# A change to a kernel

A Trainium2 kernel in Tile. Each change is traced through the code before it is run; then its result is given, and at the end why.

## The inputs

From the reference program:

~~~python
D_MODEL = 2048
BATCH = 1
SEQ = 256
DEPTH = 2
CTX_LEN = 256
GRID_W = 64
CHUNK = 128
EPS = 1e-6
A_HEADS = 4
A_DIM = 128
A_WIDTH = A_HEADS * A_DIM
B_HEADS = 8
B_KV_HEADS = 2
HEAD_DIM = 128
B_GROUP = B_HEADS // B_KV_HEADS
B_WIDTH = B_HEADS * HEAD_DIM
B_KV_WIDTH = B_KV_HEADS * HEAD_DIM
WINDOW = 128
ROPE_THETA = 10000.0
ROPE_FREQS = HEAD_DIM // 4
C_GROUPS = 4
C_DIM = 128
C_WIDTH = C_GROUPS * C_DIM
MIX_WIDTH = A_WIDTH + B_WIDTH + C_WIDTH
SPLIT_SIZES = (A_WIDTH, A_WIDTH, A_WIDTH, B_WIDTH, B_KV_WIDTH, B_KV_WIDTH, B_WIDTH, C_WIDTH, C_WIDTH)
IN_COLS = 3 * A_WIDTH + 2 * B_WIDTH + 2 * B_KV_WIDTH + 2 * C_WIDTH
NEG_INF = -1e30
kernel_name = "hybrid_gmlp_swa_fnet_diffusion_trunk"
_drawn_inputs = setup_inputs
def setup_inputs(seed: int = 0) -> dict:
    key = jax.random.key(seed)
    ks = jax.random.split(key, 20)
    nrm = jax.random.normal
    f32 = jnp.float32
    return {
        "x": nrm(ks[0], (BATCH, SEQ, D_MODEL), f32),
        "c": nrm(ks[1], (BATCH, D_MODEL), f32),
        "ctx": nrm(ks[2], (BATCH, CTX_LEN, D_MODEL), f32),
        "c_ctx": nrm(ks[3], (D_MODEL,), f32),
        "w_mod": nrm(ks[4], (DEPTH, D_MODEL, 3 * D_MODEL), f32) * D_MODEL ** -0.5,
        "b_mod": nrm(ks[5], (DEPTH, 3 * D_MODEL), f32) * 0.01,
        "g_pre": 1.0 + 0.01 * nrm(ks[6], (DEPTH, D_MODEL), f32),
        "g_post": 1.0 + 0.01 * nrm(ks[7], (DEPTH, D_MODEL), f32),
        "w_in": nrm(ks[8], (DEPTH, D_MODEL, IN_COLS), f32) * D_MODEL ** -0.5,
        "w_out": nrm(ks[9], (DEPTH, MIX_WIDTH, D_MODEL), f32) * MIX_WIDTH ** -0.5,
        "g_sgu": 1.0 + 0.01 * nrm(ks[10], (DEPTH, A_WIDTH), f32),
        "w_sgu": nrm(ks[11], (DEPTH, A_HEADS, CHUNK, CHUNK), f32) * CHUNK ** -0.5,
        "b_sgu": nrm(ks[12], (DEPTH, A_HEADS, CHUNK), f32) * 0.01,
        "sink": nrm(ks[13], (DEPTH, B_HEADS), f32) * 0.5,
        "w_fourier": nrm(ks[14], (DEPTH, C_GROUPS, C_DIM, C_DIM), f32) * C_DIM ** -0.5,
        "b_fourier": nrm(ks[15], (DEPTH, C_GROUPS, C_DIM), f32) * 0.01,
    }
def setup_inputs(seed=0):
    import zlib
    import numpy as np
    out = dict(_drawn_inputs(seed))
    spreads = {}
    factors = {'b_mod': 3.051,
     'g_pre': 5.301,
     'g_post': 7.411,
     'g_sgu': 8.0,
     'b_sgu': 8.0,
     'sink': 8.0,
     'b_fourier': 8.0}
    for name, (base, spread) in spreads.items():
        noise = np.random.default_rng([zlib.crc32(name.encode()), seed]).standard_normal(out[name].shape)
        drawn = base * np.exp(spread * noise) if base else spread * noise
        out[name] = __import__('jax').numpy.asarray(drawn.astype(out[name].dtype))
    for name, factor in factors.items():
        out[name] = (out[name] * factor).astype(out[name].dtype)
    return out
~~~

## The kernel

This version passes the check below. Parts that the changes do not touch are left out, as marked.

~~~python
from contextlib import ExitStack
import concourse.bass as bass
import concourse.tile as tile
from concourse import mybir
from concourse._compat import with_exitstack
F32 = mybir.dt.float32
F32R = mybir.dt.float32r
BF16 = mybir.dt.bfloat16
AF = mybir.ActivationFunctionType
ALU = mybir.AluOpType
P = 128
D = 2048
KT = D // P
S = 256
T = 2 * S
EPS = 1e-6
SCALE = 128 ** -0.5
NEG = -1e30
COL = dict(au=0, av=512, ag=1024, q=1536, k=2560, v=2816, bg=3072, cx=4096, cg=4608)
def units():
    u = []
    u += [("av", COL["av"], 512, 4 * i, 4) for i in range(4)]
# ... lines 23 to 33 stand in the diff
UIDX = {}
for _i, _u in enumerate(UNITS):
    UIDX.setdefault(_u[0], []).append(_i)
CONST = [("cos", 256), ("sin", 256), ("ident", 128), ("m0", 128), ("m1", 128), ("cc", 128),
         ("sc", 128), ("ct", 512), ("nst", 512), ("sel", 2), ("selq", 512)]
COFF, _o = {}, 0
for _n, _w in CONST:
    COFF[_n] = (_o, _w)
    _o += _w
NCONST = _o
VEC = [("bmod", 48), ("gpre", 16), ("gpost", 16), ("gsgu", 4), ("bf", 4)]
VOFF, _o = {}, 0
for _n, _w in VEC:
    VOFF[_n] = (_o, _w)
    _o += _w
NVEC = _o
@with_exitstack
def trunk_kernel(ctx: ExitStack, tc: tile.TileContext, xT, xhalf, cT, wmod, win, wout, const, vec,
                 wmat, bs, sink, out):
    nc = tc.nc
    V, A, G, PE, DMA = nc.vector, nc.scalar, nc.gpsimd, nc.tensor, nc.sync
    pool = ctx.enter_context(tc.tile_pool(name="sb", bufs=1))
    psum = ctx.enter_context(tc.tile_pool(name="ps", bufs=1, space=bass.MemoryType.PSUM))
    cnt = [0]
    def sb(shape, dt, tag, bufs=1):
# ... lines 59 to 65 stand in the diff
    def ms_ps(name="ms"):
        cnt[0] += 1
        return psum.tile([P, 512], F32, tag="ms", bufs=2, name=f"ps_{name}_{cnt[0]}")
    ct = sb([P, KT, 2], F32, "ct")
    DMA.dma_start(ct, cT)
    vecs = sb([P, 2, NVEC], F32, "vecs")
    DMA.dma_start(vecs, vec)
    cst = sb([P, NCONST], F32, "cst")
    ones = sb([P, P], F32, "ones")
    V.memset(ones, 1.0)
    mhalf = sb([P, 4], F32, "mhalf")
    V.memset(mhalf, -0.5)
    cs = sb([P, KT, 2], F32, "cs")
    A.activation(cs, ct, AF.Silu)
    cpad = sb([P, KT, 32], F32, "kt0")
    V.memset(cpad, 0.0)
    V.tensor_copy(cpad[:, :, 0:2], cs)
    class low:
        def __init__(self, n):
            self.n = n
        def __enter__(self):
            self.p = tc.cur_priority
            tc.cur_priority = self.p + self.n
        def __exit__(self, *a):
            tc.cur_priority = self.p
    def cc(name):
        o, w = COFF[name]
        return cst[:, o:o + w]
    def vc(l, name):
        o, w = VOFF[name]
        return vecs[:, l, o:o + w]
    ident = cc("ident")
    gs = [sb([P, KT, 2], F32, f"gs{l}") for l in range(2)]
    sh = [sb([P, KT, 2], F32, f"sh{l}") for l in range(2)]
    gg = [sb([P, KT, 2], F32, f"gg{l}") for l in range(2)]
    mraws = [0]
    def mod_cols(l, cb, ps8):
        what, j0 = cb // 4, (cb % 4) * 4
        b = vc(l, "bmod")[:, cb * 4:cb * 4 + 4].unsqueeze(2).to_broadcast([P, 4, 2])
        sl = slice(j0, j0 + 4)
        if what == 0:
            V.tensor_tensor(out=sh[l][:, sl], in0=ps8, in1=b, op=ALU.add)
        else:
            dst = (gs if what == 1 else gg)[l][:, sl]
            g = vc(l, "gpre" if what == 1 else "gpost")[:, sl].unsqueeze(2).to_broadcast([P, 4, 2])
            V.scalar_tensor_tensor(out=dst, in0=ps8, scalar=1.0 if what == 1 else 0.0, in1=b,
                                   op0=ALU.add, op1=ALU.add)
            V.tensor_tensor(out=dst, in0=dst, in1=g, op=ALU.mult)
    def mod_pe(l, cb):
        ps = ms_ps("mod")
        for kg in range(4):
            mraws[0] += 1
            which = mraws[0] % 3
            if which == 0:
                w = sb([P, 4, 512], F32, "mraw", 1)
                DMA.dma_start(w, wmod[l, cb, kg])
                ws = [w[:, kk] for kk in range(4)]
            else:
                ws = []
                for kk in range(4):
                    w = sb([P, 512], F32, f"{'hh' if which == 1 else 'hl'}{12 + kk}")
                    DMA.dma_start(w, wmod[l, cb, kg][:, kk])
                    ws.append(w)
# ... lines 129 to 136 stand in the diff
        mod_cols(l, cb, ps[:, 0:8].rearrange("p (j s) -> p j s", s=2))
    def mod_dve(l, cb, red):
        ns = 1 if (l == 1 and cb >= 8) else 2
        acc = None
        for kg in range(4):
            w = sb([P, 4, 512], F32, "mraw", 1)
            DMA.dma_start(w, wmod[l, cb, kg])
            if acc is None:
                acc = sb([P, 2, 512], F32, "macc", 1)
            for kk in range(4):
                for s in range(ns):
                    c = cs[:, kg * 4 + kk, s:s + 1]
                    if kg == 0 and kk == 0:
                        V.tensor_scalar(out=acc[:, s], in0=w[:, kk], scalar1=c, scalar2=None, op0=ALU.mult)
                    else:
                        V.scalar_tensor_tensor(out=acc[:, s], in0=w[:, kk], scalar=c, in1=acc[:, s],
                                               op0=ALU.mult, op1=ALU.add)
            if kg < 3:
                yield
        for s in range(ns):
            t = w2k([P, 512])
            V.transpose(t, acc[:, s])
            V.tensor_reduce(out=red[:, s], in_=t.rearrange("p (b j) -> p b j", j=32),
                            axis=mybir.AxisListType.X, op=ALU.add)
        if ns == 1:
            V.tensor_copy(red[:, 1], red[:, 0])
        yield
    def mod_four(l, cbs):
        red = sb([P, 4, 2, 16], F32, "red", 1)
        for i, cb in enumerate(cbs):
            yield from mod_dve(l, cb, red[:, i])
        ps = ms_ps("modc")
        for q in range(4):
            PE.matmul(ps[:, 0:32], cc("selq")[:, q * P:(q + 1) * P],
                      red.rearrange("p c s (j q) -> p c s j q", q=4)[:, :, :, :, q], start=q == 0, stop=q == 3)
        for i, cb in enumerate(cbs):
            mod_cols(l, cb, ps[:, 8 * i:8 * i + 8].rearrange("p (s j) -> p j s", s=2))
    def mod_rest():
        yield from mod_four(0, range(8, 12))
        yield from mod_four(1, range(4, 8))
        yield from mod_four(1, range(0, 4))
        yield from mod_four(1, range(8, 12))
    mods = mod_rest()
    def mod_step(n=1, lag=150):
# ... lines 181 to 216 stand in the diff
    yo = [None] * KT
    hh = [None] * KT
    hl = [None] * KT
    def new_h(k):
        hh[k] = sb([P, T], F32R, f"hh{k}")
        hl[k] = sb([P, T], F32R, f"hl{k}")
    def make_h(l, k, rb, streams):
        t = w2k([P, T])
        for s in streams:
            sl = slice(s * S, (s + 1) * S)
            rsl = slice((s - streams[0]) * S, (s - streams[0] + 1) * S)
            V.scalar_tensor_tensor(out=t[:, sl], in0=yo[k][:, sl], scalar=gs[l][:, k, s:s + 1],
                                   in1=rb[:, rsl], op0=ALU.mult, op1=ALU.mult)
        for s in streams:
            sl = slice(s * S, (s + 1) * S)
            A.activation(hh[k][:, sl], t[:, sl], AF.Identity, bias=sh[l][:, k, s:s + 1])
        for s in streams:
            sl = slice(s * S, (s + 1) * S)
            V.scalar_tensor_tensor(out=hl[k][:, sl], in0=t[:, sl], scalar=sh[l][:, k, s:s + 1],
                                   in1=hh[k][:, sl].bitcast(F32), op0=ALU.add, op1=ALU.subtract)
    def add_sq(acc, src, sl, first):
        if first:
            A.activation(acc[:, sl], src, AF.Square)
        else:
            q = w2k([P, T])
# ... lines 242 to 254 stand in the diff
        n = S if last else T
        nt = n // P
# ... lines 257 to 263 stand in the diff
        skb = sb([P, 8], F32, "skb")
# ... lines 265 to 331 stand in the diff
                for j in range(2):
# ... lines 333 to 345 stand in the diff
                b = a ^ 1
                A.copy(rot[32 * a:32 * a + 32], ps[32 * b:32 * b + 32, 0:S])
# ... lines 348 to 380 stand in the diff
                PE.matmul(s, q[:, b * P:(b + 1) * P], kt[g], start=True, stop=False)
                PE.matmul(s[:, (1 - b) * P:(2 - b) * P], ident, cc(f"m{b}"), start=False, stop=True)
                sc.append((s, T))
                V.tensor_reduce(out=mx[:, b:b + 1], in_=s, axis=mybir.AxisListType.X, op=ALU.max)
            if not last:
                s = mm_ps("scc")
                for b in range(2):
                    PE.matmul(s[:, b * S:(b + 1) * S], q[:, S + b * P:S + (b + 1) * P], kt[g][:, CTX],
                              start=True, stop=True)
                sc.append((s, S))
                V.tensor_reduce(out=mx[:, 2:4], in_=s.rearrange("p (b k) -> p b k", k=S),
                                axis=mybir.AxisListType.X, op=ALU.max)
            nm = sb([P, 4], F32, "nm", 2)
            V.tensor_scalar(out=nm[:, :nt], in0=mx[:, :nt], scalar1=-SCALE, scalar2=nskb[:, h:h + 1],
                            op0=ALU.mult, op1=ALU.min)
# ... lines 396 to 545 stand in the diff
    t, d = np.arange(S), np.arange(P)
    freqs = (f(10000.0) ** (-np.arange(32, dtype=f) / f(32))).astype(f)
    pos = np.stack([t // 64, t % 64]).astype(f)
    ang = (pos[:, :, None] * freqs).astype(f)
    axis, half, fr = d // 64, (d // 32) % 2, d % 32
    a = ang[axis, :, fr]
    cos, sin = np.cos(a), np.sin(a) * np.where(half == 0, -1.0, 1.0)[:, None]
    i, j = np.arange(P)[:, None], np.arange(P)[None, :]
    m0 = np.where(j <= i, 0.0, NEG)
    m1 = np.where(i <= j, 0.0, NEG)
    w = 2 * np.pi * ((i * j) % P) / P
    u = 2 * np.pi * ((t[:, None] * t[None, :]) % S) / S
# ... lines 558 to 562 left out
    tab = dict(cos=cos, sin=sin, ident=np.eye(P), m0=m0, m1=m1, cc=np.cos(w), sc=np.sin(w), ct=ctm, nst=nst,
               sel=sel, selq=selq)
    return np.concatenate([tab[n].astype(f) for n, _ in CONST], 1)
def kernel(x, c, ctx, c_ctx, w_mod, b_mod, g_pre, g_post, w_in, w_out, g_sgu, w_sgu, b_sgu, sink,
# ... lines 567 to 570 left out
    from concourse import mybir as _mybir
    from concourse.bass_utils import run_bass_kernel_spmd as _run
    A = np.ascontiguousarray
# ... lines 574 to 576 left out
    xs = np.stack([x[0].T, ctx[0].T])
    arrays = {
        "xT": A(np.concatenate([xs[0], xs[1]], 1).reshape(KT, P, T)),
        "xhalf": A(xs.reshape(2, 2, 8, P, S).transpose(0, 1, 3, 2, 4)),
        "cT": A(np.stack([c[0], c_ctx]).reshape(2, KT, P).transpose(2, 1, 0)),
        "wmod": A(w_mod.reshape(2, 4, 4, P, 12, 512).transpose(0, 4, 1, 3, 2, 5)),
        "win": A(np.stack([np.stack([
            w_in[l, k0 * P:(k0 + kn) * P, c0:c0 + w].reshape(kn, P, w).transpose(1, 0, 2).reshape(P, 2048)
            for _, c0, w, k0, kn in UNITS]) for l in range(2)])),
        "wout": A(w_out.reshape(2, KT, P, KT, P)[:, [0, 1, 2, 3, 12, 13, 14, 15, 4, 5, 6, 7, 8, 9, 10, 11]]
                  .transpose(0, 3, 2, 1, 4).reshape(2, KT, P, 2048)),
        "const": A(_consts()),
        "vec": A(np.concatenate([b_mod.reshape(2, 48, P), g_pre.reshape(2, 16, P), g_post.reshape(2, 16, P),
                                 g_sgu.reshape(2, 4, P), b_fourier], 1).transpose(2, 0, 1)),
        "wmat": A(np.stack([w_sgu.transpose(0, 3, 1, 2), w_fourier.transpose(0, 2, 1, 3)], 1)),
        "bs": A(b_sgu),
        "sink": A(sink),
# ... lines 594 to 596 left out
    for name, a in arrays.items():
        ins[f"in_{name}_dram"] = a
        args.append(nc.dram_tensor(f"in_{name}_dram", a.shape, _mybir.dt.from_np(a.dtype), kind="ExternalInput").ap())
    args.append(nc.dram_tensor("out_0_dram", (KT, P, S), _mybir.dt.from_np(np.dtype("float32")),
# ... lines 601 to 605 left out
    return np.ascontiguousarray(got.reshape(D, S).T)[None]
~~~

## The check

Each version is built for the chip and then run in the instruction-level simulator with its race detector on. The run must end, and the outputs must be finite and agree with the reference within bounds. A version can fail by a data race, a semaphore race, a deadlock, NaN or inf, wrong values, a read of memory that it has not written, or a refusal by the build. The simulator fills memory that was never written with NaN and refuses most reads of bytes that still belong to an earlier tile. Tile gives a tile its slot at its first write; tiles of one tag take their slots in the order in which the code first writes them, while other ready work may be reordered; a deadlock over slots is found when the kernel is built.

## Change 1, to the kernel above

~~~diff
--- before.py
+++ after.py
@@ -23,11 +23,11 @@
     u += [("au01", COL["au"], 256, 8 * i, 8) for i in range(2)]
     u += [(f"au{h}", COL["au"] + 128 * h, 128, 0, 16) for h in (2, 3)]
     u += [(f"cx{h}", COL["cx"] + 128 * h, 128, 0, 16) for h in range(4)]
+    u += [(f"ag{h}", COL["ag"] + 128 * h, 128, 0, 16) for h in range(4)]
+    u += [(f"cg{h}", COL["cg"] + 128 * h, 128, 0, 16) for h in range(4)]
     u += [(f"k{h}", COL["k"] + 128 * h, 128, 0, 16) for h in range(2)]
     u += [("v", COL["v"], 256, 8 * i, 8) for i in range(2)]
     u += [(f"q{h}", COL["q"] + 128 * h, 128, 0, 16) for h in range(8)]
-    u += [(f"ag{h}", COL["ag"] + 128 * h, 128, 0, 16) for h in range(4)]
-    u += [(f"cg{h}", COL["cg"] + 128 * h, 128, 0, 16) for h in range(4)]
     u += [(f"bg{h}", COL["bg"] + 128 * h, 128, 0, 16) for h in range(8)]
     return u
 UNITS = units()
@@ -59,7 +59,7 @@
         cnt[0] += 1
         return pool.tile(shape, dt, tag=tag, bufs=bufs, name=f"{tag}_{cnt[0]}")
     def w2k(shape, dt=F32):
-        return sb(shape, dt, "w2k", 9)
+        return sb(shape, dt, "w2k", 8)
     def mm_ps(name="mm"):
         cnt[0] += 1
         return psum.tile([P, 512], F32, tag="mm", bufs=6, name=f"ps_{name}_{cnt[0]}")
@@ -129,8 +129,11 @@
             for kk in range(4):
                 PE.matmul(ps[32 * kk:32 * kk + 32], cpad[:, kg * 4 + kk], ws[kk], start=kg == 0,
                           stop=kg == 3, tile_position=(0, 32 * kk))
+            if kg < 3:
+                yield
         r = w2k([P, 512])
         V.tensor_copy(r, ps)
+        yield
         ps = ms_ps("modc")
         for j in range(4):
             PE.matmul(ps[:, 2 * j:2 * j + 2], r[:, j * P:(j + 1) * P], cc("sel"), start=True, stop=True)
@@ -181,36 +184,81 @@
         with low(lag):
             for _ in range(n):
                 next(mods, None)
-    def load_w(src, shape):
-        raw = sb([P, 2048], F32, "raw", 2)
-        DMA.dma_start(raw, src)
-        parts = []
-        for i in range(2):
-            r = raw[:, i * 1024:(i + 1) * 1024]
-            hi = sb([P, 1024], F32R, "whi", 3)
+    class Later:
+        def __init__(self):
+            self.now, self.tasks = 0.0, []
+        def add(self, gen, delay=0.0):
+            self.tasks.append([self.now + delay, gen])
+        def step(self, t):
+            d = next(t[1], None)
+            if d is None:
+                self.tasks.remove(t)
+            else:
+                t[0] = max(t[0], self.now) + d
+        def tick(self, dt):
+            self.now += dt
+            for t in list(self.tasks):
+                if t[0] <= self.now:
+                    self.step(t)
+        def flush(self):
+            while self.tasks:
+                self.step(min(self.tasks, key=lambda t: t[0]))
+    later = Later()
+    class Stream:
+        AHEAD = 3
+        def __init__(self):
+            self.src, self.raws, self.out, self.pos, self.stop = [], {}, [], 0, 0
+            for l in range(2):
+                def half(name, i, h):
+                    return (win[l, UIDX[name][i]], (l, UIDX[name][i]), h)
+                for i in range(2):
+                    self.src += [half("av", 2 * i, 0), half("au01", i, 0), half("av", 2 * i, 1),
+                                 half("av", 2 * i + 1, 0), half("au01", i, 1), half("av", 2 * i + 1, 1)]
+                for i, u in enumerate(UNITS):
+                    if u[0] not in ("av", "au01"):
+                        self.src += [(win[l, i], (l, i), 0), (win[l, i], (l, i), 1)]
+                for j in range(KT):
+                    self.src += [(wout[l, j], (l, "o", j), 0), (wout[l, j], (l, "o", j), 1)]
+        def emit(self):
+            src, key, h = self.src[len(self.out)]
+            if key not in self.raws:
+                raw = sb([P, 2048], F32, "raw", 2)
+                DMA.dma_start(raw, src)
+                self.raws[key] = raw
+            r = self.raws[key][:, h * 1024:(h + 1) * 1024]
+            hi = sb([P, 1024], F32R, "whi", 4)
             A.copy(hi, r)
-            lo = sb([P, 1024], F32R, "wlo", 3)
+            lo = sb([P, 1024], F32R, "wlo", 4)
             V.tensor_tensor(out=lo, in0=r, in1=hi.bitcast(F32), op=ALU.subtract)
-            parts.append((hi, lo))
-        return parts
+            self.out.append((hi, lo))
+        def next(self):
+            while len(self.out) < min(self.pos + 1 + self.AHEAD, self.stop or len(self.src)):
+                self.emit()
+            self.pos += 1
+            return self.out[self.pos - 1]
+    W = Stream()
     def mm3(ps, st, mv, start, stop):
         PE.matmul(ps, st[0], mv[0], start=start, stop=False)
         PE.matmul(ps, st[0], mv[1], start=False, stop=False)
         PE.matmul(ps, st[1], mv[0], start=False, stop=stop)
+    def part(w, c):
+        return w[0][:, c], w[1][:, c]
     def rstd_cols(sums, n, dim):
         t = sb([P, 4], F32, "rs_a", 2)
         V.tensor_scalar(out=t[:, :n], in0=sums, scalar1=1.0 / dim, scalar2=EPS, op0=ALU.mult, op1=ALU.add)
         r = sb([P, 4], F32, "rs_b", 2)
         G.tensor_tensor(out=r[:, :n], in0=t[:, :n], in1=mhalf[:, :n], op=ALU.pow)
         return r
-    def rstd_bcast(acc, n, dim):
-        ps = ms_ps("rs")
-        for j in range(n):
-            PE.matmul(ps[:, j:j + 1], acc[:, j * P:(j + 1) * P], ones[:, 0:1], start=True, stop=True)
-        r = rstd_cols(ps[:, 0:n], n, dim)
+    def rstd_diag(sums, n, dim):
+        r = rstd_cols(sums, n, dim)
         dg = w2k([P, n, P])
         for j in range(n):
             V.tensor_scalar(out=dg[:, j], in0=ident, scalar1=r[:, j:j + 1], scalar2=None, op0=ALU.mult)
+        return dg
+    def col_sums(ps, q, n, start=True, stop=True):
+        for j in range(n):
+            PE.matmul(ps[:, j:j + 1], q[:, j * P:(j + 1) * P], ones[:, 0:1], start=start, stop=stop)
+    def bcast(dg, n):
         ps = ms_ps("rb")
         PE.matmul(ps[:, 0:n * P], ones, dg.rearrange("p a b -> p (a b)"), start=True, stop=True)
         return ps
@@ -242,13 +290,23 @@
             A.activation(q[:, sl], src, AF.Square)
             V.tensor_tensor(out=acc[:, sl], in0=acc[:, sl], in1=q[:, sl], op=ALU.add)
     FULL, LAT, CTX = slice(0, T), slice(0, S), slice(S, T)
-    def tunit(src, h, n):
-        parts = load_w(src, None)
+    PASS = 0.648 / T
+    def tunit(n, sl=None):
+        sl = slice(0, n) if sl is None else sl
         ps = mm_ps("t")
         for k in range(KT):
-            hi, lo = parts[k // 8]
+            if k % 8 == 0:
+                w = W.next()
             c = slice((k % 8) * P, (k % 8 + 1) * P)
-            mm3(ps[:, 0:n], (hi[:, c], lo[:, c]), (hh[k][:, 0:n], hl[k][:, 0:n]), k == 0, k == KT - 1)
+            mm3(ps[:, sl], part(w, c), (hh[k][:, sl], hl[k][:, sl]), k == 0, k == KT - 1)
+            later.tick(PASS * n)
+        return ps
+    def hold_unit(ws, sl):
+        ps = mm_ps("t")
+        for k in range(KT):
+            c = slice((k % 8) * P, (k % 8 + 1) * P)
+            mm3(ps[:, sl], part(ws[k // 8], c), (hh[k][:, sl], hl[k][:, sl]), k == 0, k == KT - 1)
+            later.tick(PASS * (sl.stop - sl.start))
         return ps
     def layer(l):
         last = l == 1
@@ -257,7 +315,7 @@
         ysl = (lambda k: yo[k][:, S:T]) if last else (lambda k: yo[k])
         ws = sb([P, 4, P], F32, "ws")
         DMA.dma_start(ws, wmat[l, 0])
-        wf = sb([P, 4, P], F32, "wf")
+        wf = w2k([P, 4, P])
         DMA.dma_start(wf, wmat[l, 1])
         bsb = sb([P, 4, P], F32, "bsb")
         DMA.dma_start(bsb, bs[l][None].to_broadcast([P, 4, P]))
@@ -265,67 +323,64 @@
         DMA.dma_start(skb, sink[l][None].to_broadcast([P, 8]))
         nskb = sb([P, 8], F32, "nskb")
         V.tensor_scalar(out=nskb, in0=skb, scalar1=-1.0, scalar2=None, op0=ALU.mult)
-        def w_unit(name, i=0):
-            return win[l, UIDX[name][i]]
         av = [mm_ps("av") for _ in range(nt)]
         au = [mm_ps("au") for _ in range(2)]
-        avw = auw = None
-        for k in range(KT):
+        for k in range(KT):
+            prep_h(l, k)
+            if k % 2 == 0:
+                avw = W.next()
             if k % 4 == 0:
-                if l == 0:
-                    mod_pe(0, 4 + k // 4)
-                    mod_pe(0, k // 4)
-                avw = load_w(w_unit("av", k // 4), None)
-            if k % 8 == 0:
-                auw = load_w(w_unit("au01", k // 8), None)
-            prep_h(l, k)
-            hi, lo = avw[(k % 4) // 2]
+                auw = W.next()
             c = slice((k % 2) * 512, (k % 2 + 1) * 512)
             for t in range(nt):
                 ts = slice(t * P, (t + 1) * P)
-                mm3(av[t], (hh[k][:, ts], hl[k][:, ts]), (hi[:, c], lo[:, c]), k == 0, k == KT - 1)
-            hi, lo = auw[(k % 8) // 4]
+                mm3(av[t], (hh[k][:, ts], hl[k][:, ts]), part(avw, c), k == 0, k == KT - 1)
+            between(l, k, 0)
             for j in range(2):
                 c = slice((k % 4) * 256 + j * P, (k % 4) * 256 + (j + 1) * P)
-                mm3(au[j][:, 0:n], (hi[:, c], lo[:, c]), (hh[k][:, 0:n], hl[k][:, 0:n]), k == 0, k == KT - 1)
-        after_h(l)
-        vt = [w2k([P, 512]) for _ in range(nt)]
-        ss = sb([P, 4], F32, "ss")
-        for t in range(nt):
-            A.activation(vt[t], av[t], AF.Gelu_apprx_tanh)
-        for t in range(nt):
-            A.activation(av[t], vt[t], AF.Square, accum_out=ss[:, t:t + 1])
-        for j in range(2):
-            A.activation(ysl(j), au[j][:, 0:n], AF.Gelu_apprx_tanh)
-        r = rstd_cols(ss[:, 0:nt], nt, 512)
-        for t in range(nt):
-            V.tensor_scalar(out=vt[t], in0=vt[t], scalar1=r[:, t:t + 1], scalar2=None, op0=ALU.mult)
-        for h in range(4):
-            if h >= 2:
-                ps = tunit(w_unit(f"au{h}"), hh, n)
-                A.activation(ysl(h), ps[:, 0:n], AF.Gelu_apprx_tanh)
-                mod_step()
-        for h in range(4):
-            ps = ms_ps("mix")
+                mm3(au[j][:, 0:n], part(auw, c), (hh[k][:, 0:n], hl[k][:, 0:n]), k == 0, k == KT - 1)
+            between(l, k, 1)
+            later.tick(PASS * 512 * nt + PASS * n * 2)
+        if l == 0:
+            for k in range(KT):
+                yo[k] = sb([P, T], F32, f"yo{k}")
+        def branch_a():
+            vt = [w2k([P, 512]) for _ in range(nt)]
+            ss = sb([P, 4], F32, "ss")
             for t in range(nt):
-                PE.matmul(ps[:, t * P:(t + 1) * P], vt[t][:, h * P:(h + 1) * P], ws[:, h], start=True, stop=True)
-            m = w2k([P, nt, P])
-            V.scalar_tensor_tensor(out=m, in0=ps[:, 0:n].rearrange("p (t q) -> p t q", q=P),
-                                   scalar=vc(l, "gsgu")[:, h:h + 1],
-                                   in1=bsb[:, h].unsqueeze(1).to_broadcast([P, nt, P]),
-                                   op0=ALU.mult, op1=ALU.add)
-            V.tensor_tensor(out=ysl(h), in0=ysl(h), in1=m.rearrange("p t q -> p (t q)"), op=ALU.mult)
+                A.activation(vt[t], av[t], AF.Gelu_apprx_tanh)
+            for t in range(nt):
+                A.activation(av[t], vt[t], AF.Square, accum_out=ss[:, t:t + 1])
+            for j in range(2):
+                A.activation(ysl(j), au[j][:, 0:n], AF.Gelu_apprx_tanh)
+            r = rstd_cols(ss[:, 0:nt], nt, 512)
+            for t in range(nt):
+                V.tensor_scalar(out=vt[t], in0=vt[t], scalar1=r[:, t:t + 1], scalar2=None, op0=ALU.mult)
+            yield 12.0 if l == 0 else 7.0
+            for h in range(4):
+                ps = ms_ps("mix")
+                for t in range(nt):
+                    PE.matmul(ps[:, t * P:(t + 1) * P], vt[t][:, h * P:(h + 1) * P], ws[:, h], start=True, stop=True)
+                m = w2k([P, nt, P])
+                V.scalar_tensor_tensor(out=m, in0=ps[:, 0:n].rearrange("p (t q) -> p t q", q=P),
+                                       scalar=vc(l, "gsgu")[:, h:h + 1],
+                                       in1=bsb[:, h].unsqueeze(1).to_broadcast([P, nt, P]),
+                                       op0=ALU.mult, op1=ALU.add)
+                V.tensor_tensor(out=ysl(h), in0=ysl(h), in1=m.rearrange("p t q -> p (t q)"), op=ALU.mult)
+                yield (12.0 if h == 1 else 2.0) if l == 0 else (7.0 if h == 1 else 2.0)
         mg = sb([P, 4, 2, P], F32, "mg")
-        for j, nm in enumerate(("cc", "sc")):
-            ps = ms_ps("mg")
-            PE.matmul(ps, cc(nm), wf.rearrange("p g d -> p (g d)"), start=True, stop=True)
-            V.tensor_copy(mg[:, :, j], ps.rearrange("p (g d) -> p g d", d=P))
+        def fourier_mats():
+            for j, nm in enumerate(("cc", "sc")):
+                ps = ms_ps("mg")
+                PE.matmul(ps, cc(nm), wf.rearrange("p g d -> p (g d)"), start=True, stop=True)
+                V.tensor_copy(mg[:, :, j], ps.rearrange("p (g d) -> p g d", d=P))
+            yield 0.0
         ctm = cc("ct").rearrange("p (j t) -> p j t", t=S)
         nstm = cc("nst").rearrange("p (j t) -> p j t", t=S)
-        for g in range(4):
-            ps = tunit(w_unit(f"cx{g}"), hh, n)
+        def fourier(g, ps):
             x = w2k([P, n])
             A.copy(x, ps[:, 0:n])
+            yield 1.8
             z = mm_ps("z")
             for s in range(n // S):
                 a = ms_ps("f1")
@@ -333,13 +388,13 @@
                     PE.matmul(a[:, j * 256:(j + 1) * 256], x[:, (2 * s + j) * P:(2 * s + j + 1) * P],
                               mg[:, g].rearrange("p a b -> p (a b)"), start=True, stop=True)
                 a1 = w2k([P, 2, 256])
-                V.tensor_copy(a1, a.rearrange("p (j d) -> p j d", d=256))
+                (A.copy if s else V.tensor_copy)(a1, a.rearrange("p (j d) -> p j d", d=256))
+                yield 1.8
                 zs = z[:, s * S:(s + 1) * S]
                 for j in range(2):
                     PE.matmul(zs, a1[:, j, 0:P], ctm[:, j], start=j == 0, stop=False)
                     PE.matmul(zs, a1[:, j, P:256], nstm[:, j], start=False, stop=j == 1)
             A.activation(ysl(12 + g), z[:, 0:n], AF.Identity, bias=vc(l, "bf")[:, g:g + 1])
-            mod_step()
         def rope(dst, ps):
             rot = sb([P, S], F32, "rot", 2)
             for a in range(4):
@@ -348,33 +403,14 @@
             V.tensor_tensor(out=dst, in0=ps[:, 0:S], in1=cc("cos"), op=ALU.mult)
             V.tensor_tensor(out=rot, in0=rot, in1=cc("sin"), op=ALU.mult)
             V.tensor_tensor(out=dst, in0=dst, in1=rot, op=ALU.add)
-        kt = []
-        for j in range(2):
-            ps = tunit(w_unit(f"k{j}"), hh, T)
-            t = sb([P, T], F32, f"kt{j}")
-            rope(t[:, LAT], ps)
-            A.copy(t[:, CTX], ps[:, S:T])
-            kt.append(t)
-            mod_step()
-        vv = sb([P, 4, 256], F32, "vv")
-        vps = [mm_ps("v") for _ in range(4)]
-        for k in range(KT):
-            if k % 8 == 0:
-                vw = load_w(w_unit("v", k // 8), None)
-            hi, lo = vw[(k % 8) // 4]
-            c = slice((k % 4) * 256, (k % 4 + 1) * 256)
-            for t in range(4):
-                ts = slice(t * P, (t + 1) * P)
-                mm3(vps[t][:, 0:256], (hh[k][:, ts], hl[k][:, ts]), (hi[:, c], lo[:, c]), k == 0, k == KT - 1)
-        for t in range(4):
-            A.copy(vv[:, t], vps[t][:, 0:256])
-        mod_step(2)
-        def attn_scores(h, ps):
+        kt, vv = [], None
+        def attention(h, ps):
             g = h // 4
             q = w2k([P, n])
             rope(q[:, LAT], ps)
             if not last:
                 A.copy(q[:, CTX], ps[:, S:T])
+            yield 3.5
             sc, mx = [], sb([P, 4], F32, "mx", 2)
             for b in range(2):
                 s = mm_ps("sc")
@@ -396,150 +432,229 @@
             es = sb([P, 4], F32, "es", 2)
             A.activation(es[:, :nt], nm[:, :nt], AF.Exp, bias=skb[:, h:h + 1])
             den = sb([P, 4], F32, "den", 2)
-            ps_ = []
+            prob = []
             for i, (s, w) in enumerate(sc):
                 p = w2k([P, T])
                 for b in range(T // w):
                     c = i + b
                     A.activation(p[:, b * w:(b + 1) * w], s[:, b * w:(b + 1) * w], AF.Exp, scale=SCALE,
                                  bias=nm[:, c:c + 1], accum_out=den[:, c:c + 1])
-                ps_.append(p)
+                prob.append(p)
             V.tensor_tensor(out=den[:, :nt], in0=den[:, :nt], in1=es[:, :nt], op=ALU.add)
             V.reciprocal(den[:, :nt], den[:, :nt])
             for i, (s, w) in enumerate(sc):
                 for b in range(T // w):
                     c = i + b
-                    V.tensor_scalar(out=ps_[i][:, b * w:(b + 1) * w], in0=ps_[i][:, b * w:(b + 1) * w],
+                    V.tensor_scalar(out=prob[i][:, b * w:(b + 1) * w], in0=prob[i][:, b * w:(b + 1) * w],
                                     scalar1=den[:, c:c + 1], scalar2=None, op0=ALU.mult)
-            return ps_
-        def attn_out(h, prob):
-            g = h // 4
+            yield 9.0 if not last else 7.0
             o = mm_ps("o")
             pts = []
-            for half in range(2):
+            for half in range(2 if last else 3):
                 tp = ms_ps("tp")
                 for j in range(2):
                     for b in range(2):
                         kk = 2 * half + j
-                        PE.transpose(tp[:, (2 * j + b) * P:(2 * j + b + 1) * P],
-                                     prob[b][:, kk * P:(kk + 1) * P], ident)
+                        src = prob[b][:, kk * P:(kk + 1) * P] if half < 2 else \
+                            prob[2][:, b * S + j * P:b * S + (j + 1) * P]
+                        PE.transpose(tp[:, (2 * j + b) * P:(2 * j + b + 1) * P], src, ident)
                 pt = w2k([P, 2, S])
-                (A.copy if half else V.tensor_copy)(pt, tp.rearrange("p (j q) -> p j q", q=S))
+                (V.tensor_copy if half == 1 else A.copy)(pt, tp.rearrange("p (j q) -> p j q", q=S))
                 pts.append(pt)
+                if half:
+                    yield 1.3
             for kk in range(4):
                 PE.matmul(o[:, LAT], vv[:, kk, g * P:(g + 1) * P], pts[kk // 2][:, kk % 2],
                           start=kk == 0, stop=kk == 3)
             if not last:
-                tp = ms_ps("tp")
                 for j in range(2):
-                    for b in range(2):
-                        PE.transpose(tp[:, (2 * j + b) * P:(2 * j + b + 1) * P],
-                                     prob[2][:, b * S + j * P:b * S + (j + 1) * P], ident)
-                pt = w2k([P, 2, S])
-                V.tensor_copy(pt, tp.rearrange("p (j q) -> p j q", q=S))
-                for j in range(2):
-                    PE.matmul(o[:, CTX], vv[:, 2 + j, g * P:(g + 1) * P], pt[:, j], start=j == 0, stop=j == 1)
+                    PE.matmul(o[:, CTX], vv[:, 2 + j, g * P:(g + 1) * P], pts[2][:, j], start=j == 0, stop=j == 1)
             V.tensor_copy(ysl(4 + h), o[:, 0:n])
-        pend = None
-        for h in range(8):
-            ps = tunit(w_unit(f"q{h}"), hh, n)
-            if pend is not None:
-                attn_out(h - 1, pend)
-            pend = attn_scores(h, ps)
-            mod_step()
-        gates = [(f"ag{h}", h) for h in range(4)] + [(f"cg{h}", 12 + h) for h in range(4)] + \
-                [(f"bg{h}", 4 + h) for h in range(8)]
-        for i, (nm, k) in enumerate(gates):
-            ps = tunit(w_unit(nm), hh, n)
-            if i == 0:
-                attn_out(7, pend)
+        def gate(k, ps):
             th = w2k([P, n])
             A.activation(th, ps[:, 0:n], AF.Tanh, scale=0.5)
             V.scalar_tensor_tensor(out=th, in0=th, scalar=1.0, in1=ps[:, 0:n], op0=ALU.add, op1=ALU.mult)
             V.scalar_tensor_tensor(out=ysl(k), in0=th, scalar=0.5, in1=ysl(k), op0=ALU.mult, op1=ALU.mult)
+        later.add(branch_a())
+        later.add(fourier_mats(), 3.0)
+        later.tick(0.0)
+        for h in (2, 3):
+            ps = tunit(n)
+            A.activation(ysl(h), ps[:, 0:n], AF.Gelu_apprx_tanh)
             mod_step()
-        order = [k for _, k in gates]
+        after_start(l)
+        for g in range(4):
+            ps = tunit(n)
+            later.add(fourier(g, ps))
+            later.tick(0.0)
+            mod_step()
+        for h in range(4):
+            ps = tunit(n)
+            gate(h, ps)
+            mod_step()
+        for g in range(4):
+            ps = tunit(n)
+            gate(12 + g, ps)
+            mod_step()
+        later.flush()
+        for j in range(2):
+            ps = tunit(T)
+            t = sb([P, T], F32, f"kt{j}")
+            rope(t[:, LAT], ps)
+            A.copy(t[:, CTX], ps[:, S:T])
+            kt.append(t)
+            mod_step()
+        vv = sb([P, 4, 256], F32, "vv")
+        vps = [mm_ps("v") for _ in range(4)]
+        for k in range(KT):
+            if k % 4 == 0:
+                w = W.next()
+            c = slice((k % 4) * 256, (k % 4 + 1) * 256)
+            for t in range(4):
+                ts = slice(t * P, (t + 1) * P)
+                mm3(vps[t][:, 0:256], (hh[k][:, ts], hl[k][:, ts]), part(w, c), k == 0, k == KT - 1)
+        for t in range(4):
+            A.copy(vv[:, t], vps[t][:, 0:256])
+        mod_step(2)
+        for h in range(8):
+            ps = tunit(n)
+            later.add(attention(h, ps))
+            later.tick(0.0)
+            mod_step()
+        for h in range(8):
+            ps = tunit(n)
+            if h == 7:
+                later.flush()
+            gate(4 + h, ps)
+            mod_step()
+        later.flush()
+        order = list(range(4)) + list(range(12, 16)) + list(range(4, 12))
         src = [ysl(k) for k in range(KT)]
-        for k in order:
-            new_h(k)
-            A.copy(hh[k][:, 0:n], src[k])
-            V.tensor_tensor(out=hl[k][:, 0:n], in0=src[k], in1=hh[k][:, 0:n].bitcast(F32), op=ALU.subtract)
+        for i, k in enumerate(order):
+            new_h(i)
+            A.copy(hh[i][:, 0:n], src[k])
+            V.tensor_tensor(out=hl[i][:, 0:n], in0=src[k], in1=hh[i][:, 0:n].bitcast(F32), op=ALU.subtract)
+    def o_evac(l, j, ps, o, acc, streams, first):
+        for s in streams:
+            sl = slice(s * S, (s + 1) * S)
+            osl = slice(0, S) if l == 1 else sl
+            A.activation(o[:, osl], ps[:, sl], AF.Copy, scale=gg[l][:, j, s:s + 1])
+        sl = slice(streams[0] * S, (streams[-1] + 1) * S)
+        add_sq(acc, ps[:, sl], sl, first)
+    def out_proj(l):
         acc = sb([P, T], F32, "acc")
-        osl = []
-        for j in range(KT):
-            parts = load_w(wout[l, j], None)
-            ps = mm_ps("o")
-            for i, k in enumerate(order):
-                hi, lo = parts[i // 8]
-                c = slice((i % 8) * P, (i % 8 + 1) * P)
-                mm3(ps[:, 0:n], (hi[:, c], lo[:, c]), (hh[k][:, 0:n], hl[k][:, 0:n]), i == 0, i == KT - 1)
-            if last:
-                o = yo[j][:, S:T]
-            else:
-                yo[j] = sb([P, T], F32, f"yo{j}")
-                o = yo[j]
-            for s in range(n // S):
-                sl = slice(s * S, (s + 1) * S)
-                A.activation(o[:, sl], ps[:, sl], AF.Copy, scale=gg[l][:, j, s:s + 1])
-            add_sq(acc, ps[:, 0:n], slice(0, n), j == 0)
+        if l == 1:
+            for j in range(KT):
+                ps = tunit(S)
+                o_evac(l, j, ps, yo[j][:, S:T], acc, [0], j == 0)
+                mod_step()
+            return acc
+        for j in range(KT - HELD):
+            ps = tunit(T)
+            yo[j] = sb([P, T], F32, f"yo{j}")
+            o_evac(l, j, ps, yo[j], acc, [0, 1], j == 0)
             mod_step()
+        held = []
+        W.stop = len(W.src) // 2
+        for j in range(KT - HELD, KT):
+            held.append([W.next(), W.next()])
+            ps = hold_unit(held[-1], LAT)
+            yo[j] = sb([P, T], F32, f"yo{j}")
+            o_evac(l, j, ps, yo[j], acc, [0], False)
+        later.add(boundary(0, acc, [sb([P, 8, S], F32, "raw", 2) for _ in range(2)]), 1.0)
+        for j in range(KT - HELD, KT):
+            ps = hold_unit(held[j - KT + HELD], CTX)
+            o_evac(l, j, ps, yo[j], acc, [1], False)
+        W.stop = 0
+        later.flush()
         return acc
-    ORDER = [0, 1, 2, 3] + [12, 13, 14, 15] + list(range(4, 12))
-    DMA.dma_start(cst, const)
-    for k in range(KT):
-        yo[k] = sb([P, T], F32, f"yo{k}")
-        DMA.dma_start(yo[k], xT[k])
-    acc0 = sb([P, T], F32, "acc")
-    for k in range(KT):
-        add_sq(acc0, yo[k], FULL, k == 0)
-    rb_now = [rstd_bcast(acc0, 4, D)]
-    rb0 = w2k([P, T])
-    V.tensor_copy(rb0, rb_now[0])
+    HELD = 2
+    rbs = {}
+    def boundary(s, acc, x0s):
+        sl = slice(s * S, (s + 1) * S)
+        for j in range(2):
+            DMA.dma_start(x0s[j], xhalf[s, j])
+        ps = ms_ps("rs")
+        col_sums(ps, acc[:, sl], 2)
+        dg = rstd_diag(ps[:, 0:2], 2, D)
+        yield 1.8
+        rb = bcast(dg, 2)
+        cs_ps = ms_ps("rs2")
+        pend = []
+        for k in range(KT):
+            V.tensor_tensor(out=yo[k][:, sl], in0=yo[k][:, sl], in1=rb[:, 0:S], op=ALU.mult)
+            V.tensor_tensor(out=yo[k][:, sl], in0=yo[k][:, sl], in1=x0s[k // 8][:, k % 8], op=ALU.add)
+            q = w2k([P, S])
+            A.activation(q, yo[k][:, sl], AF.Square)
+            pend.append(q)
+            if k % 4 == 3:
+                yield 3.2
+                for i, q in enumerate(pend):
+                    col_sums(cs_ps, q, 2, start=k - 3 + i == 0, stop=k - 3 + i == KT - 1)
+                pend = []
+        dg = rstd_diag(cs_ps[:, 0:2], 2, D)
+        yield 1.8
+        rb = bcast(dg, 2)
+        r = sb([P, S], F32, "rbs", 2)
+        V.tensor_copy(r, rb[:, 0:S])
+        rbs[s] = r
     def prep_h(l, k):
+        new_h(k)
         if l == 0:
-            new_h(k)
             make_h(0, k, rb0, [0, 1])
+        else:
+            make_h(1, k, rbs[0], [0])
+    pe_mods = []
+    def between(l, k, half):
+        if l or k >= 12:
+            return
+        i = k // 4
+        if k % 4 == 0 and half == 0:
+            pe_mods.append(mod_pe(0, 5 + i))
+            pe_mods.append(mod_pe(0, 1 + i))
+        todo = {0: (0, 2), 1: (1, 2), 2: (2, 2), 3: (1, 1)}[k % 4][half]
+        for _ in range(todo):
+            while pe_mods and next(pe_mods[0], "end") == "end":
+                pe_mods.pop(0)
+                if not pe_mods:
+                    break
+    def after_start(l):
+        if l == 1:
+            later.add(boundary_ctx())
+    def boundary_ctx():
+        yield from boundary(1, state["acc"], [sb([P, 8, S], F32, "mraw", 1) for _ in range(1)] +
+                            [sb([P, 8, S], F32, "raw", 2)])
+        for k in range(KT):
+            make_h(1, k, rbs[1], [1])
+    state = {}
+    with tc.manual_schedule(engines={mybir.EngineType.PE}):
+        m = mod_pe(0, 4)
+        list(m)
+        for k in range(KT):
             yo[k] = sb([P, T], F32, f"yo{k}")
-        else:
-            new_h(k)
-            make_h(1, k, rbl[0], [0])
-    rbl = [None]
-    state = {}
-    def after_h(l):
-        if l == 1:
-            boundary(1)
-            for k in range(KT):
-                make_h(1, k, rbl[0], [1])
-    def boundary(s):
-        sl = slice(s * S, (s + 1) * S)
-        rb = rstd_bcast(state["acc"][:, sl], 2, D)
-        a2 = sb([P, S], F32, "acc2")
-        for j in range(2):
-            x0 = sb([P, 8, S], F32, "raw", 2)
-            DMA.dma_start(x0, xhalf[s, j])
-            for kk in range(8):
-                k = 8 * j + kk
-                V.tensor_tensor(out=yo[k][:, sl], in0=yo[k][:, sl], in1=rb[:, 0:S], op=ALU.mult)
-                V.tensor_tensor(out=yo[k][:, sl], in0=yo[k][:, sl], in1=x0[:, kk], op=ALU.add)
-                if k == 0:
-                    A.activation(a2, yo[k][:, sl], AF.Square)
-                else:
-                    q = w2k([P, S])
-                    A.activation(q, yo[k][:, sl], AF.Square)
-                    V.tensor_tensor(out=a2, in0=a2, in1=q, op=ALU.add)
-        rb = rstd_bcast(a2, 2, D)
-        rbs = sb([P, S], F32, "rbs")
-        V.tensor_copy(rbs, rb[:, 0:S])
-        rbl[0] = rbs
-    state["acc"] = layer(0)
-    boundary(0)
-    acc = layer(1)
-    mod_step(100)
-    rb = rstd_bcast(acc[:, LAT], 2, D)
-    for k in range(KT):
-        V.tensor_tensor(out=yo[k][:, CTX], in0=yo[k][:, CTX], in1=rb[:, 0:S], op=ALU.mult)
-        V.tensor_tensor(out=yo[k][:, LAT], in0=yo[k][:, LAT], in1=yo[k][:, CTX], op=ALU.add)
-        DMA.dma_start(out[k], yo[k][:, LAT])
+            DMA.dma_start(yo[k], xT[k])
+        DMA.dma_start(cst, const)
+        acc0 = sb([P, T], F32, "acc")
+        for k in range(KT):
+            add_sq(acc0, yo[k], FULL, k == 0)
+        ps = ms_ps("rs")
+        col_sums(ps, acc0, 4)
+        dg = rstd_diag(ps[:, 0:4], 4, D)
+        rb = bcast(dg, 4)
+        rb0 = w2k([P, T])
+        V.tensor_copy(rb0, rb)
+        list(mod_pe(0, 0))
+        layer(0)
+        state["acc"] = out_proj(0)
+        layer(1)
+        acc = out_proj(1)
+        ps = ms_ps("rs")
+        col_sums(ps, acc[:, LAT], 2)
+        rb = bcast(rstd_diag(ps[:, 0:2], 2, D), 2)
+        for k in range(KT):
+            V.tensor_tensor(out=yo[k][:, CTX], in0=yo[k][:, CTX], in1=rb[:, 0:S], op=ALU.mult)
+            (G if k % 2 else V).tensor_tensor(out=yo[k][:, LAT], in0=yo[k][:, LAT], in1=yo[k][:, CTX], op=ALU.add)
+            DMA.dma_start(out[k], yo[k][:, LAT])
 def _consts():
     import numpy as np
     f = np.float32
~~~

### Trace

1. The diff in order:
 - `units()`: the `ag`, `cg` units move ahead of `k`, `v`, `q`; `win` indices follow `UNITS`.
 - `w2k`: 9 slots become 8.
 - `mod_pe`: becomes a generator with yields; PSUM tag `ms`, SBUF `cst` through `cc("sel")`.
 - `Later`, `Stream`: a software clock, and weight prefetch over tags `raw` (2), `whi` (4), `wlo` (4).
 - `rstd_diag`, `col_sums`, `bcast`: the old broadcast in pieces, tags `ms`, `w2k`.
 - `tunit`, `hold_unit`: 16 k-steps into tag `mm` (6 banks), each ending in a clock tick.
 - `layer`: `wf` moves to `w2k`; branch A, Fourier and attention become generators; `hh`/`hl` are reused by position.
 - `out_proj`, `boundary`, `between`, `after_start`: the projection, normalization and context boundary are interleaved.
 - Main: PE gets a manual schedule; `mod_pe(0, 4)` comes first and the `cst` DMA comes later; final adds alternate G and V.

2. Unit order. `Stream` enumerates `UNITS` after `av` and `au01`: au2, au3, cx, ag, cg, k, v, q, bg. `layer` consumes exactly that order. The host packs `win` from the same `UNITS`. One layer has 12 + 68 + 32 = 112 halves, so `len(W.src) // 2` is 112. This closes.

3. Halves in the first loop. At k=0, `next()` gives av0 half 0 and au0 half 0; at k=2, av0 half 1; at k=4, av1 half 0 and au0 half 1; at k=6, av1 half 1. An `av` half holds two k of 512 columns and `au01` four k of 256, matching both `c` slices. At k=14 av3 half 1 ends the sequence.

4. Can `whi` with 4 slots stall? At k=0, half 4 is emitted while halves 0 to 3 live. Half 0 ends at k=1 and half 4 is first needed at k=4. Half 5 gets a slot by k=3 and is needed at k=6. In `raw`, av0 is fully read by half 2 before av1 loads for half 3. No cycle appears here.

5. Held units. Fourteen `tunit` calls in `out_proj(0)` bring the position to 108 of 112, with 111 emitted. `W.stop` caps emission at 112, so the held halves are 108 to 111, four slots. `raw` is then free for `boundary(0)`. This closes.

6. SBUF bytes per partition, rounded to 32: `ct`, `vecs`, `cst`, `ones`, `mhalf`, `cs` 128+704+10784+512+32+128 = 12288; `kt0`/`kt1` 4096; `gs`/`sh`/`gg` 768; `mraw` 8192; `hh`/`hl` 65536; `yo` 32768; `macc`, `red` 4608; `w2k` 16384; `raw` 16384; `whi`/`wlo` 32768; `ws`, `bsb` 4096; `skb`, `nskb`, `ss` 96; `mg`, `rot`, `vv` 10240; small statistics 384; `acc` 2048; `rbs` 2048. The sum is 212704, against 208 KiB = 212992 by the SBUF page of the Trainium skill. It fits by 288 bytes on that approximate limit.

7. Start of main. Who writes `cst` before its first read? The top of the kernel has only `cst = sb([P, NCONST], F32, "cst")`. The sole write is `DMA.dma_start(cst, const)`. The new code runs `m = mod_pe(0, 4)` and `list(m)` before it. `list` drains all yields: kg 0 to 3 fill `ps`, `r` takes the copy, and the last segment runs `PE.matmul(ps[:, 2 * j:2 * j + 2], r[...], cc("sel"), ...)` for j=0 to 3. `cc("sel")` is a slice of `cst`.

8. Can dependency tracking turn that read into a wait for the DMA? The matmul is traced first, and the DMA second; the dependency runs from read to later write, not the reverse. PE's manual order does not help, because tracing order decides the producer. The earlier version issued the `cst` DMA before any `layer` call, hence before any `mod_pe`. The four matmuls read a tile that no instruction has written, on every schedule. The columns feed `mod_cols`, so `gs[0]` columns 0 to 3 would be built from unwritten data too.

9. `mod_pe` inside the loop: each block of four k offers 11 steps while two modulation generators have 8 yields. They finish before k=4, 8 and 12, so `gs` and `sh` columns exist before `prep_h`, and the borrowed `hh12`..`hl15` tags are finished before `new_h(12)`. This closes.

10. Layer 1: context data. `ysl(k)` is `yo[k][:, S:T]` there. Branch A's first step writes `ysl(0)` and `ysl(1)`, the two `tunit` passes write `ysl(2)` and `ysl(3)`, and only then does `after_start(1)` add `boundary_ctx()`. That boundary reads `yo[k][:, CTX]` as layer 0's output. Rows 0 to 3 have been overwritten. The earlier version ran `after_h` before these writes. This is a wrong-value fault if the kernel runs that far.

11. Layer 1: `ms`, 2 banks. With clock zero at `later.add(branch_a())`, one tick is 0.324. The boundary starts at 10.692, writes `rb` at 12.636 and first writes `cs_ps` at 15.876. Branch A's h=2 `mix` comes at 16.524 and needs a bank. `rb` is read up to k=15 and `cs_ps` is written up to k=15. Fourier 0 requests `f1` at 17.496 and writes `ysl(12)` at 19.44; the boundary's multiply of `yo[12]` is traced at 22.356, after that write.

12. So `mix` waits for `rb` or `cs_ps`; both wait for k=12 of the boundary; that waits for Fourier 0's write; that waits for `f1`, which follows `mix` in tag `ms`. This is a slot cycle, later in the program than step 7.

13. Final adds: `G if k % 2` takes SBUF operands only, legal since no PSUM operand is present.

14. Three faults stand: the unwritten `cst` read, the layer 1 slot cycle and the overwritten context rows. The `cst` read is met first in program order and is certain on every schedule. The slot cycle could instead be what the build reports, if the early read is not noticed before scheduling, or if that read itself waits for a slot. The forecast is a read of memory never written, at `cc("sel")` in the first `mod_pe`, with deadlock as the nearest alternative.

Verdict before the run: it reads memory that it has not written, or goes out of bounds (chance of passing: 2 in 100).

### Result

The version deadlocked.

~~~text
DeadlockException: Deadlock detected!
Tile ps_mix_1133_6627 (needed by I-6628, InstMatmult from kernel.py::363) is waiting for a slot of tag 'ms' of pool 'ps' (bufs=2); all of that tag's slots are held by ps_rb_1115_6529, ps_rs2_1116_6531.
Tile whi_1139_6656 (needed by I-6657, InstTensorCopy from kernel.py::230) is waiting for a slot of tag 'whi' of pool 'sb' (bufs=4); all of that tag's slots are held by whi_1101_6448, whi_1107_6490, whi_1122_6553, whi_1127_6590.
Tile raw_1160_6790 (needed by I-6791, InstDMACopy from kernel.py::226) is waiting for a slot of tag 'raw' of pool 'sb' (bufs=2); all of that tag's slots are held by raw_1110_6498, raw_1138_6654.
Tile mraw_1197_6989 (needed by I-6990, InstDMACopy from kernel.py::146) is waiting for a slot of tag 'mraw' of pool 'sb' (bufs=1); all of that tag's slots are held by mraw_1167_6842.
Tile macc_1168_6844 (needed by I-6845, InstTensorScalarPtr from kernel.py::153) is waiting for a slot of tag 'macc' of pool 'sb' (bufs=1); all of that tag's slots are held by macc_1094_6406.
If the tiles on a line above must be live at the same time, raise bufs= for their tag or give some of them another tag.
  line 717, in kernel: with _tile.TileContext(nc) as tc:
~~~

## Trying a fix

Steps 11 and 12 found it: `ps_mix_1133` waits while `ps_rb_1115` and `ps_rs2_1116` hold both `ms` banks. Finishing `boundary_ctx()` before branch A also cures step 10. Step 8's `cst` read, a late `sh[1]` write and interleaved starts in `cs_ps` are mended too.

~~~diff
--- before.py
+++ after.py
@@ -476,12 +476,15 @@
             V.scalar_tensor_tensor(out=th, in0=th, scalar=1.0, in1=ps[:, 0:n], op0=ALU.add, op1=ALU.mult)
             V.scalar_tensor_tensor(out=ysl(k), in0=th, scalar=0.5, in1=ysl(k), op0=ALU.mult, op1=ALU.mult)
+        after_start(l)
+        later.tick(0.0)
+        early = [tunit(n) for _ in range(2)] if last else []
+        later.flush()
         later.add(branch_a())
         later.add(fourier_mats(), 3.0)
         later.tick(0.0)
         for h in (2, 3):
-            ps = tunit(n)
+            ps = early[h - 2] if last else tunit(n)
             A.activation(ysl(h), ps[:, 0:n], AF.Gelu_apprx_tanh)
             mod_step()
-        after_start(l)
         for g in range(4):
             ps = tunit(n)
@@ -562,4 +565,5 @@
             yo[j] = sb([P, T], F32, f"yo{j}")
             o_evac(l, j, ps, yo[j], acc, [0], False)
+            mod_step()
         later.add(boundary(0, acc, [sb([P, 8, S], F32, "raw", 2) for _ in range(2)]), 1.0)
         for j in range(KT - HELD, KT):
@@ -581,4 +585,5 @@
         rb = bcast(dg, 2)
         cs_ps = ms_ps("rs2")
+        V.memset(cs_ps[:, 0:2], 0.0)
         pend = []
         for k in range(KT):
@@ -591,5 +596,5 @@
                 yield 3.2
                 for i, q in enumerate(pend):
-                    col_sums(cs_ps, q, 2, start=k - 3 + i == 0, stop=k - 3 + i == KT - 1)
+                    col_sums(cs_ps, q, 2, start=False, stop=k - 3 + i == KT - 1)
                 pend = []
         dg = rstd_diag(cs_ps[:, 0:2], 2, D)
@@ -629,4 +634,5 @@
     state = {}
     with tc.manual_schedule(engines={mybir.EngineType.PE}):
+        DMA.dma_start(cst, const)
         m = mod_pe(0, 4)
         list(m)
@@ -634,5 +640,4 @@
             yo[k] = sb([P, T], F32, f"yo{k}")
             DMA.dma_start(yo[k], xT[k])
-        DMA.dma_start(cst, const)
         acc0 = sb([P, T], F32, "acc")
         for k in range(KT):
~~~

The context boundary now interleaves only with two `tunit` passes: `ms` needs two banks, `mm` six (two `av`, two `au`, two passes), and `raw` two. The added steps raise 48 to 50; step 49 writes `sh[1]`. In `cs_ps`, column 1's start would clear column 0's written-bits, so a zero memset replaces starts, the idiom on the Trainium skill's PSUM page. Layer 1's attention peaks at six of eight `w2k` slots. Unscheduled later code is the remaining risk. Chance of passing: 77 in 100.

The patched version stopped with an error in the simulator.

~~~text
RuntimeError: I-5827: start=False matmul into ps_rs2_962_5774 outside an open accumulation group in that PSUM bank (none started, already stopped, or the data belongs to another group): missing start=True?
~~~

### A second try, on top of the first

The first fault is gone: the build schedules everything and the run reaches `boundary(0, ...)`. The first patch fell short in `cs_ps`: I-5827 is a `start=False` matmul into `ps_rs2_962_5774`, where no matmul had opened a group, and a memset opens none. Restoring `start=start` per column would not do: column 1's start clears the bank's written-bits, so column 0's second matmul would overwrite its first sum. `stop` has the same slip: at k=15, column 0 would close the group before column 1's last matmul. The repair tried here opens one group over both columns and closes it once. A zero matmul opens it, as the full-width score matmul does before `cc(f"m{b}")` is added to a slice. Its zeros fit beside `mhalf` in one 32-byte unit.

~~~diff
--- before.py
+++ after.py
@@ -74,6 +74,7 @@
     ones = sb([P, P], F32, "ones")
     V.memset(ones, 1.0)
-    mhalf = sb([P, 4], F32, "mhalf")
-    V.memset(mhalf, -0.5)
+    mhalf = sb([P, 8], F32, "mhalf")
+    V.memset(mhalf[:, 0:4], -0.5)
+    V.memset(mhalf[:, 4:8], 0.0)
     cs = sb([P, KT, 2], F32, "cs")
     A.activation(cs, ct, AF.Silu)
@@ -258,5 +259,6 @@
     def col_sums(ps, q, n, start=True, stop=True):
         for j in range(n):
-            PE.matmul(ps[:, j:j + 1], q[:, j * P:(j + 1) * P], ones[:, 0:1], start=start, stop=stop)
+            PE.matmul(ps[:, j:j + 1], q[:, j * P:(j + 1) * P], ones[:, 0:1], start=start,
+                      stop=stop and (start or j == n - 1))
     def bcast(dg, n):
         ps = ms_ps("rb")
@@ -585,5 +587,5 @@
         rb = bcast(dg, 2)
         cs_ps = ms_ps("rs2")
-        V.memset(cs_ps[:, 0:2], 0.0)
+        PE.matmul(cs_ps[:, 0:2], ones, mhalf[:, 4:6], start=True, stop=False)
         pend = []
         for k in range(KT):
~~~

One start now covers both `cs_ps` columns, all 32 sums add to it, and only column 1's last matmul stops it. Calls with `start=True` keep a start and stop per column. `mhalf` grows from 16 to 32 bytes, so the padded total stays 212704. Slots are unchanged, since `cs_ps` is still first written just after `rb`. Layer 1 has not yet been simulated: its values, above all the moved context boundary, are the risk. Chance of passing: 85 in 100.

The patched version passed the check.

The run confirms that the slots resolve and the outputs agree; the patched version was not run on a chip. The patch cures the fault but gives up an overlap: in layer 1 the context boundary runs only beside two `tunit` passes, and the flush puts the rest before branch A and Fourier. The move of the `cst` DMA and the added `mod_step()` were not tested alone. The first try's memset idiom holds for the chip, but this check refused it, so on that point the second patch only satisfies the check.

## Why change 1 failed

The rule comes from the stated check and from the manual schedule: a tag's slots go out in code order, and PE keeps program order. A request for a slot never ends its wait when every tile that holds a slot of its tag needs, for its release, a matmul that stands behind that request in PE order. Before the change, `after_h` traced the whole boundary at once, with no mix between.

For the error after the first try, the simulator's rule for these `start=False` matmuls is that each needs an open group in its bank. The earlier boundary summed squares on the Vector engine in `a2`, so it never interleaved two PSUM groups.

On a chip. The build stops while the instructions are being ordered, so no program exists and nothing reaches a chip.

The build stops while the instructions are being ordered, so no program exists and nothing reaches a chip.

The trace in hindsight. Steps 11 and 12 found this cycle. Step 14 went wrong: it ranked by program order and put `cc("sel")` first. The check builds before it simulates, and slot deadlocks are found at build, so step 12 had to precede step 7. Step 12 also missed the shorter path for `rs2`: its later `col_sums` follow mix in PE order.

The `cst` read of steps 7 and 8 and the overwritten rows of step 10 follow from the code, but no run showed either. The patched version issues the `cst` DMA before `mod_pe(0, 4)` and finishes the context boundary before branch A writes.

Step 14's count of three was short. No step examined the starts in `col_sums(cs_ps, ...)`, and none counted `mod_step`: layer 0 makes 34 calls and `out_proj(0)` 14, against 50 in all before the change. The columns of `sh[1]` are traced at the 49th call, after layer 1's first loop has read them.

To carry over. When generators are interleaved under a fixed PE order, check for each tile held across a yield whether its release needs work traced behind another request for the same tag, and whether any other slot of the tag comes free without such work. For a PSUM tile, check also whether a start in its bank falls between the matmuls of a sum that is still open there. Count the steps of a generator whose results are read later. Rank a slot cycle found at build ahead of any fault that only the simulator can meet.
